# A change to a kernel

A Trainium2 kernel in Tile. Each change is traced through the code before it is run; then its result is given, and at the end why.

## The inputs

From the reference program:

~~~python
D_MODEL = 1024
BATCH = 1
SEQ = 512
DEPTH = 1
DEC_BATCH = 8
DEC_SEQ = 8
PAST_LEN = 4096
PAGE_SIZE = 128
N_META = 16
D_POOL = D_MODEL
POOL_WINDOWS = (2, 4, 8, 16)
N_POOL_GROUPS = len(POOL_WINDOWS)
POOL_GROUP_DIM = D_POOL // N_POOL_GROUPS
POOL_BUF = max(POOL_WINDOWS) - 1
D_INNER = 2 * D_MODEL
SSD_HEAD_DIM = 64
SSD_HEADS = D_INNER // SSD_HEAD_DIM
SSD_GROUPS = 4
HEADS_PER_GROUP = SSD_HEADS // SSD_GROUPS
D_STATE = 128
CONV_WIDTH = 4
CONV_DIM = D_INNER + 2 * SSD_GROUPS * D_STATE
CHUNK = 128
D_FF = 2816
FFN_CONV_WIDTH = 3
EPS = 1e-6
OFF_U = 0
OFF_Z = OFF_U + D_POOL
OFF_XBC = OFF_Z + D_INNER
OFF_DT = OFF_XBC + CONV_DIM
OFF_GA = OFF_DT + SSD_HEADS
OFF_GB = OFF_GA + D_MODEL
D_IN_TOTAL = OFF_GB + D_MODEL
kernel_name = 'hybrid_pool_ssd_convffn_step'
_first_inputs = setup_inputs
_narrow_inputs = setup_inputs
~~~

The reference program's inputs, by name, type and shape:

~~~text
x_prompt: float32 [1, 512, 1024]
x_sample: float32 [8, 8, 1024]
state_pool: float32 [1, 8, 15, 1024]
state_conv: float32 [1, 8, 3, 3072]
state_ssm: float32 [1, 8, 32, 64, 128]
state_ffn: float32 [1, 8, 2, 5632]
meta_tokens: float32 [16, 1024]
norm1_w: float32 [1, 1024]
w_in: float32 [1, 1024, 8224]
pool_w: float32 [1, 4, 256, 256]
pool_scale: float32 [1, 1024]
w_pool_out: float32 [1, 1024, 1024]
conv_w: float32 [1, 4, 3072]
conv_b: float32 [1, 3072]
dt_bias: float32 [1, 32]
a_log: float32 [1, 32]
d_skip: float32 [1, 32]
ssd_norm_w: float32 [1, 2048]
w_ssd_out: float32 [1, 2048, 1024]
w_o: float32 [1, 1024, 1024]
norm2_w: float32 [1, 1024]
w_up: float32 [1, 1024, 5632]
ffn_conv_w: float32 [1, 3, 5632]
ffn_conv_b: float32 [1, 5632]
w_down: float32 [1, 2816, 1024]
final_norm_w: float32 [1024]
~~~

## The kernel

This version passes the check below. Parts that the changes do not touch are left out, as marked.

~~~python
from contextlib import ExitStack
import concourse.bass as bass
import concourse.tile as tile
from concourse import mybir
from concourse.masks import make_identity
from concourse._compat import with_exitstack
F32 = mybir.dt.float32
F32R = mybir.dt.float32r
AF = mybir.ActivationFunctionType
ALU = mybir.AluOpType
NMETA, NP, NB, NJ = 16, 512, 8, 8
LP = NMETA + NP
NS = NB * NJ
T = LP + NS
A0 = 14
NA = T - A0
NY = T - NMETA
DM = 1024
KD = DM // 128
OFF_Z, OFF_X, OFF_B, OFF_C, OFF_DT, OFF_GA, OFF_GB = 1024, 3072, 5120, 5632, 6144, 6176, 7200
DFF = 2816
NF = DFF // 128
EPS = 1e-6
FULL = ((0, 296), (296, 592))
ALIVE = ((14, 304), (304, 592))
WBUFS = 2
PXB = 5
GHALF = ((0, 288), (288, 576))
CHUNKS = ((0, 128), (128, 128), (256, 128), (384, 128), (512, 80))
# ... lines 30 to 37 left out
):
    nc = tc.nc
    V, S, G, PE, DMA = nc.vector, nc.scalar, nc.gpsimd, nc.tensor, nc.sync
    cp = ctx.enter_context(tc.tile_pool(name="cp", bufs=1))
    wp = ctx.enter_context(tc.tile_pool(name="wp", bufs=1))
    ep = ctx.enter_context(tc.tile_pool(name="ep", bufs=1))
    sp = ctx.enter_context(tc.tile_pool(name="sp", bufs=1))
    pp = ctx.enter_context(tc.tile_pool(name="pp", bufs=1, space=bass.MemoryType.PSUM))
    dp = ctx.enter_context(tc.tile_pool(name="dp", bufs=1, space=bass.MemoryType.DRAM))
    count = [0]
    def nm(s):
        count[0] += 1
        return f"{s}{count[0]}"
    def slot(shape, dt=F32):
        return sp.tile(shape, dt, tag="T", bufs=9, name=nm("t"))
    def big(shape, dt=F32):
        return sp.tile(shape, dt, tag="S", bufs=20, name=nm("s"))
    def ext_tile(w=728):
        return ep.tile([128, w], F32, tag="ext", bufs=3, name=nm("ext"))
    def acc_tile(shape=(128, 620)):
        return ep.tile(list(shape), F32, tag="acc", bufs=3, name=nm("acc"))
    def tmp_tile(shape=(128, 512)):
        return ep.tile(list(shape), F32, tag="tmp", bufs=3, name=nm("tmp"))
    def mm_tile():
        return pp.tile([128, 512], F32, tag="mm", bufs=8 - PXB, name=nm("mm"))
    def px_tile():
        return pp.tile([128, 512], F32, tag="px", bufs=PXB, name=nm("px"))
    def f(ap):
        return ap.bitcast(F32)
    raws = {}
    def load_w(src, k0, kb, cols):
        key = (id(src), k0, kb, cols)
        if key not in raws:
            n = sum(w for _, w in cols)
            wr = wp.tile([128, 2048], F32, tag="wr", bufs=2, name=nm("wr"))[:, :kb * n].rearrange("p (k c) -> p k c", k=kb)
            o = 0
            for c, w in cols:
                DMA.dma_start(
                    out=wr[:, :, o:o + w],
                    in_=src[k0 * 128:(k0 + kb) * 128, c:c + w].rearrange("(k p) c -> p k c", p=128),
                )
                o += w
            if len(raws) == 2:
                del raws[next(iter(raws))]
            raws[key] = wr
        return raws[key]
    def split_w(wr, kb, n, spare=None):
        if spare:
            both = spare([128, 4, 128], F32R)
            wh, wl = both[:, 0:2, :], both[:, 2:4, :]
        else:
            wh = wp.tile([128, 8, 128], F32R, tag="wh", bufs=WBUFS, name=nm("wh"))
            wl = wp.tile([128, 8, 128], F32R, tag="wl", bufs=WBUFS, name=nm("wl"))
        S.activation(wh[:, :kb, :n], wr, AF.Copy)
        V.tensor_tensor(wl[:, :kb, :n], wr, f(wh[:, :kb, :n]), ALU.subtract)
        return wh, wl
    def mm3(o, w, k, m, act, a, b, first, last):
        (wh, wl), (hi, lo) = w, act
        PE.matmul(o, wl[:, k, :m], hi[:, a:b], start=first, stop=False)
        PE.matmul(o, wh[:, k, :m], hi[:, a:b], start=False, stop=False)
        PE.matmul(o, wh[:, k, :m], lo[:, a:b], start=False, stop=last)
    pend, due = [], []
    class Unit:
        def __init__(self, raw, at, kbs, acts, halves, post, n=128):
            self.raw, self.at, self.kbs, self.acts, self.halves, self.post, self.n = raw, at, kbs, acts, halves, post, n
            self.ws, self.k_outer, self.new, self.late, self.spare = None, False, mm_tile, False, big
            self.mate, self.mates = None, False
        def split(self):
            if self.ws is None:
                wr = self.raw() if callable(self.raw) else load_w(*self.raw)
                self.ws, k0 = [], 0
                for kb in self.kbs:
                    w = split_w(wr[:, k0:k0 + kb, self.at:self.at + self.n], kb, self.n, self.spare if kb == 2 else None)
                    self.ws += [(w, k) for k in range(kb)]
                    k0 += kb
                self.pss = []
        def product(self, halves=None, piece=None):
            acts, K = self.acts(), len(self.ws)
            if halves is None:
                halves = self.halves
            if not piece:
                self.pss += [self.new() for _ in halves]
            pss = self.pss[-len(halves):]
            cuts = [1] * K if self.k_outer else self.kbs
            k0 = 0
            if piece is not None:
                k0, cuts = sum(cuts[:piece]), cuts[piece:piece + 1]
            for kb in cuts:
                for (a, b), ps in zip(halves, pss):
                    for k in range(k0, k0 + kb):
                        w, i = self.ws[k]
                        mm3(ps[:self.n, :b - a], w, i, self.n, acts[k], a, b, k == 0, k == K - 1)
                k0 += kb
        def finish(self):
            for fn in due:
                fn()
            due.clear()
            now = pend[:]
            pend.clear()
            if self.late:
                due.append(lambda: self.post(self.pss))
            else:
                self.post(self.pss)
            due[:0] = [fn() for fn in now]
    def run(seq, nxt_units=()):
        units = [x for x in seq if isinstance(x, Unit)] + list(nxt_units)[:2]
        for u in units[:2]:
            u.split()
        i = 2
        for x in seq:
            if isinstance(x, Unit):
                if x.mate:
                    x.product(piece=0)
                    x.mate.product(piece=0)
                    x.product(piece=1)
                elif x.mates:
                    x.product(piece=1)
                else:
                    x.product()
                x.finish()
                if i < len(units):
                    units[i].split()
                i += 1
            else:
                x()
    def weave(units, steps):
        out, done = [], 0
        for i, u in enumerate(units):
            out.append(u)
            upto = (len(steps) * (i + 1)) // len(units)
            out += steps[done:upto]
            done = upto
        return out + steps[done:]
    def pairs(n, dt, new=big):
        return [new([128, 2, T], dt) for _ in range(n // 2)]
    def blk(tiles, k):
        return tiles[k // 2][:, k % 2, :]
    def inv_root(v4, tmp, out):
        S.activation(tmp, v4, AF.Sqrt)
        V.reciprocal(out, tmp)
        V.tensor_tensor(out, out, v4, ALU.mult)
        V.tensor_tensor(out, out, tmp, ALU.add)
        V.reciprocal(out, out)
    def load_x(c):
        xt = slot([128, DM])
        if c == 0:
            DMA.dma_start(out=xt[0:16, :], in_=meta_tokens[:, :])
            DMA.dma_start(out=xt[16:128, :], in_=x_prompt[0, 0:112, :])
        elif c < 4:
            DMA.dma_start(out=xt, in_=x_prompt[0, 128 * c - 16:128 * c + 112, :])
        else:
            DMA.dma_start(out=xt[0:16, :], in_=x_prompt[0, 496:512, :])
            DMA.dma_start(out=xt[16:80, :], in_=x_sample.rearrange("b j d -> (b j) d"))
        return xt
    n1r = slot([1, DM])
    DMA.dma_start(out=n1r, in_=norm1_w[0:1, :])
    xts = [load_x(0)]
    n1b = slot([128, DM])
    xts += [load_x(c) for c in range(1, 5)]
    ident = cp.tile([128, 128], F32, name="ident")
    make_identity(nc, ident)
    ones = cp.tile([128, 128], F32, name="ones")
    V.memset(ones, 1.0)
    eps4 = cp.tile([128, 2], F32, name="eps4")
    V.memset(eps4, EPS / 4)
    S.activation(eps4[:, 1:2], eps4[:, 0:1], AF.Sqrt)
    hnh, hnl = pairs(KD, F32R), pairs(KD, F32R)
    nv = cp.tile([128, 3, 8], F32, name="nv")
    POOLED, xin = (2, 4), list(xts)
    def tile_sq(c):
        q = CHUNKS[c][1]
        v, tmp = (nv[:q, i, c:c + 1] for i in range(2))
        S.activation(big([128, DM])[:q, :], xin[c][:q, :], AF.Square, accum_out=v)
        S.activation(tmp, v, AF.Sqrt, scale=0.25 / DM, bias=eps4[:q, 0:1])
    def tile_root(c):
        q = CHUNKS[c][1]
        v, tmp, r = (nv[:q, i, c:c + 1] for i in range(3))
        V.tensor_scalar(v, v, 0.25 / DM, EPS / 4, op0=ALU.mult, op1=ALU.add)
        V.reciprocal(r, tmp)
        V.scalar_tensor_tensor(r, r, v, tmp, op0=ALU.mult, op1=ALU.add)
        V.reciprocal(r, r)
    def tile_weight(c):
        q = CHUNKS[c][1]
        xw = big([128, DM])
        G.tensor_tensor(xw[:q, :], xts[c][:q, :], n1b[:q, :], ALU.mult)
        xts[c] = xw
    def tile_norm(c):
        q = CHUNKS[c][1]
        xt, r = xts[c][:q, :], nv[:q, 2, c:c + 1]
        if c in POOLED:
            S.activation(xt, xt, AF.Copy, scale=r)
        else:
            V.scalar_tensor_tensor(xt, xt, r, n1b[:q, :], op0=ALU.mult, op1=ALU.mult)
    turned = {}
    def tile_turn(c):
        q = CHUNKS[c][1]
        turned[c] = []
        for h in range(4):
            ps = px_tile().rearrange("p (k t) -> p k t", k=4)
            turned[c].append(ps)
            for k in range(2):
                PE.transpose(ps[:, k, :q], xts[c][:q, (2 * h + k) * 128:(2 * h + k + 1) * 128], ident[:q, :q])
    def tile_split(c):
        t0, q = CHUNKS[c]
        for h, ps in enumerate(turned[c]):
            hi, lo = hnh[h][:, :, t0:t0 + q], hnl[h][:, :, t0:t0 + q]
            S.activation(hi, ps[:, 0:2, :q], AF.Copy)
            V.tensor_tensor(lo, ps[:, 0:2, :q], f(hi), ALU.subtract)
    def spread_w():
        for u in range(2):
            ps = mm_tile()
            PE.matmul(ps, ones[0:1, :], n1r[:, 512 * u:512 * u + 512], start=True, stop=True)
            V.tensor_copy(n1b[:, 512 * u:512 * u + 512], ps)
    def warm_up(n):
        ps = mm_tile()
        for _ in range(n):
            PE.matmul(ps[:, 0:128], ones, ones, start=True, stop=True)
    hn = [(blk(hnh, k), blk(hnl, k)) for k in range(KD)]
    def in_units(cols, halves, post, n=128):
        out = []
        for i, c in enumerate(cols):
            if i % 2 == 0:
                two = cols[i:i + 2]
                if len(two) == 2 and two[1] == two[0] + 128:
                    load = ((two[0], 256),)
                else:
                    load = tuple((x, n) for x in two)
            out.append(Unit((w_in_m, 0, KD, load), 128 * (i % 2), [KD], lambda: hn, halves,
                            lambda pss, i=i: post(i, pss), n))
        return out
    def mat_units(src, k0, kbs, wide, acts, halves, post):
        out = []
        for m in range(KD):
            out.append(Unit((src, k0, sum(kbs), ((128 * wide * (m // wide), 128 * wide),)), 128 * (m % wide), kbs,
                            acts, halves, lambda pss, m=m: post(m, pss)))
        return out
    w_in_m, w_po_m, w_so_m, w_o_m, w_up_m, w_dn_m = (w[0] for w in (w_in, w_pool_out, w_ssd_out, w_o, w_up, w_down))
    plT = slot([128, 8, 124])
    prm = cp.tile([128, 8, 4], F32, name="prm")
    scT = cp.tile([128, 24, 29], F32, tag="feat", name="scT")
    rows = []
    def load_params():
        DMA.dma_start(out=o_sp[0, :, 0:7, :], in_=state_pool[0, :, 8:15, :])
        r = big([124, DM])
        DMA.dma_start(out=r[0:120, :], in_=state_pool[0].rearrange("b r c -> (b r) c"))
        DMA.dma_start(out=r[120:121, :], in_=pool_scale[0:1, :])
        DMA.dma_start(out=r[121:122, :], in_=norm2_w[0:1, :])
        DMA.dma_start(out=r[122:124, :], in_=ssd_norm_w[0].rearrange("(r c) -> r c", r=2))
        rows.append(r)
        for q in range(3):
            r = big([29, DM])
            cs = slice(q * DM, (q + 1) * DM)
            DMA.dma_start(out=r[0:24, :], in_=state_conv[0].rearrange("b r c -> (b r) c")[:, cs])
            DMA.dma_start(out=r[24:28, :], in_=conv_w[0, :, cs])
# ... lines 292 to 306 left out
    def pscale(k):
        return prm[:, k, 0:1]
    def n2w(k):
        return prm[:, k, 1:2]
    def ssdw(k):
        return prm[:, k % 8, 2 + k // 8:3 + k // 8]
    WD = 224
    TAIL = slice(128, WD)
    hv = cp.tile([32, 2], F32, name="hv")
    for i, src in enumerate((dt_bias, d_skip)):
        DMA.dma_start(out=hv[:, i:i + 1], in_=src[0].rearrange("(h o) -> h o", o=1))
    al = cp.tile([128, 1], F32, name="al")
    for c in range(4):
        DMA.dma_start(out=al[32 * c:32 * c + 32, :], in_=a_log[0].rearrange("(h o) -> h o", o=1))
    cumD = dp.tile([4, 32, 128], F32, name="cumD")
    cumDt = dp.tile([32, 96], F32, name="cumDt")
    ecumD = dp.tile([4, 32, 128], F32, name="ecumD")
    ecumDt = dp.tile([32, 96], F32, name="ecumDt")
    TK = cp.tile([128, 3, 160], F32, name="TK")
    ecp = cp.tile([128, 2, 32], F32, name="ecp")
    spr = cp.tile([128, 304], F32, name="spr")
# ... lines 328 to 333 left out
        xb, e, s, s2 = (wa[:, i, :WD] for i in range(4))
        G.memset(xb, 0.0)
        G.tensor_scalar(wa[:, 1, WD:WD + 1], al, -1.0, None, op0=ALU.mult)
        p0, p1 = pss
# ... lines 338 to 343 left out
        S.activation(ea, ea, AF.Exp, scale=-1.0)
# ... lines 345 to 347 left out
        xb, e, s, s2 = (wa[:, i, :WD] for i in range(4))
        V.tensor_scalar(s, e, 2.0, None, op0=ALU.add)
# ... lines 350 to 356 left out
        V.scalar_tensor_tensor(p, p, 1.0, s, op0=ALU.add, op1=ALU.mult)
        V.tensor_scalar(xb, xb, 0.0, None, op0=ALU.max)
        dt, da, cum, ecum = (wb[:, i, :WD] for i in range(4))
        V.scalar_tensor_tensor(dt, p, 2.0, xb, op0=ALU.mult, op1=ALU.add)
# ... lines 361 to 369 left out
        S.activation(ecum, cum, AF.Exp, scale=-1.0)
# ... lines 371 to 377 left out
        S.activation(dtw, dtw, AF.Exp, scale=-1.0)
        V.tensor_tensor(dtw, dtw, dt, ALU.mult)
        for d, dtl, src in ((cumD, cumDt, cum), (ecumD, ecumDt, ecum)):
# ... lines 381 to 387 left out
        for i, src in enumerate((cum, dt, dtw)):
# ... lines 389 to 417 left out
    cm = cp.tile([128, 128], F32, name="cm")
    G.memset(cm, 1.0)
    G.affine_select(out=cm, in_=cm, pattern=[[1, 128]], compare_op=ALU.is_ge, fill=0.0, base=0, channel_multiplier=-1)
    tm = cp.tile([96, 96], F32, name="tm")
    G.memset(tm, 1.0)
    G.affine_select(out=tm, in_=tm, pattern=[[1, 96]], compare_op=ALU.is_ge, fill=0.0, base=0, channel_multiplier=-1)
    G.affine_select(out=tm[:, 32:96], in_=tm[:, 32:96], pattern=[[-8, 8], [0, 8]], compare_op=ALU.is_ge, fill=0.0,
                    base=-32, channel_multiplier=1)
    bm = cp.tile([96, 4], F32, name="bm")
    b0 = bm[0:32, :]
    G.memset(b0, 1.0)
    G.affine_select(out=b0, in_=b0, pattern=[[-8, 4]], compare_op=ALU.is_ge, fill=0.0, base=0, channel_multiplier=1)
    G.affine_select(out=b0, in_=b0, pattern=[[8, 4]], compare_op=ALU.is_ge, fill=0.0, base=7, channel_multiplier=-1)
# ... lines 431 to 434 left out
    SEG = 15 + NJ
    W = 15 + LP + NB * SEG
    def u_post(k, pss, halves=FULL):
        p0, p1 = pss
        ext = ext_tile(W + 1)
# ... lines 440 to 470 left out
    def u_state():
        urow = slot([79, DM])
        for h in range(2):
            ps = px_tile()
            for k in range(4):
                PE.transpose(ps[:79, 128 * k:128 * k + 128], un[:, 4 * h + k, :], ident)
            S.activation(urow[:, 512 * h:512 * h + 512], ps[:79, :], AF.Copy)
        DMA.dma_start(out=o_pp[0, 0], in_=urow[0:15, :])
        for b in range(NB):
            DMA.dma_start(out=o_sp[0, b, 7:15, :], in_=urow[15 + 8 * b:23 + 8 * b, :])
    def pool_post(m, pss):
        if m % 2 == 0:
            plh.extend(pairs(2, F32R))
            pll.extend(pairs(2, F32R))
        for (a, b), ps in zip(ALIVE, pss):
            hi, lo = blk(plh, m)[:, a:b], blk(pll, m)[:, a:b]
            S.activation(hi, ps[:, :b - a], AF.Copy, scale=pscale(m))
            V.scalar_tensor_tensor(lo, ps[:, :b - a], pscale(m), f(hi), op0=ALU.mult, op1=ALU.subtract)
    pool_m = []
    def pool_load():
        for i in range(2):
            t = slot([128, 2, 2, 256])
            for e in range(2):
                DMA.dma_start(out=t[:, e], in_=pool_w[0, 2 * i + e].rearrange("(k p) c -> p k c", p=128))
            pool_m.append(t)
    pool_units = [
        Unit(lambda m=m: pool_m[m // 4][:, m // 2 % 2], 128 * (m % 2), [2],
             lambda g=m // 2: [(blk(dh, 2 * g + i), blk(dl, 2 * g + i)) for i in range(2)], ALIVE,
             lambda pss, m=m: pool_post(m, pss))
# ... lines 500 to 503 left out
    mAD = dp.tile([KD, 128, NA], F32, name="mAD")
    gAD = dp.tile([KD, 128, NA], F32, name="gAD")
    tbD = dp.tile([KD, 128, NA], F32, name="tbD")
    def ga_post(m, pss):
        t = acc_tile()
        for (a, b), ps in zip(ALIVE, pss):
            S.activation(t[:, a - A0:b - A0], ps[:, :b - a], AF.Tanh, scale=0.5)
        DMA.dma_start(out=gAD[m], in_=t[:, :NA])
    def a_post(m, pss):
        t = ext_tile()
        DMA.dma_start(out=t[:, :NA], in_=gAD[m])
        for (a, b), ps in zip(ALIVE, pss):
            v = t[:, a - A0:b - A0]
            V.scalar_tensor_tensor(v, v, 1.0, ps[:, :b - a], op0=ALU.add, op1=ALU.mult)
        DMA.dma_start(out=mAD[m], in_=t[:, :NA])
    def gb_post(m, pss):
        t = acc_tile()
        for (a, b), ps in zip(ALIVE, pss):
            S.activation(t[:, a - A0:b - A0], ps[:, :b - a], AF.Tanh, scale=0.5)
        DMA.dma_start(out=tbD[m], in_=t[:, :NA])
    ncv = []
    xs, bcs = [], []
    def rows_at(dst, R, K, n, kb):
        k0 = kb - kb % n
        m = min(n, K - k0)
        return dst[:, R * k0 + kb - k0:R * (k0 + m):m].rearrange("p (i r) -> p i r", i=9)
    def conv_unit(kb, pss, dst):
        p0, p1 = pss
        ext = ext_tile()
# ... lines 533 to 542 left out
        acc = acc_tile()
# ... lines 544 to 554 left out
    def conv_post(g, i, pss):
        if i == 0:
            bcs.append(big([128, 2, T]))
        if i == 2:
            xs.extend(pairs(4, F32))
        kb = (16 + g, 20 + g, 4 * g, 4 * g + 1, 4 * g + 2, 4 * g + 3)[i]
        conv_unit(kb, pss, bcs[g][:, i, :] if i < 2 else blk(xs, 4 * g + i - 2))
    def conv_units(g):
        cols = [OFF_B + 128 * g, OFF_C + 128 * g] + [OFF_X + 128 * (4 * g + i) for i in range(4)]
        return in_units(cols, FULL, lambda i, pss: conv_post(g, i, pss))
    def rows_out(src, R, K, n, outs):
        for i, k0 in enumerate(range(0, K, n)):
            m = min(n, K - k0)
            if i % 4 == 0:
                ps, rw = px_tile(), slot([R * n, 4, 128])
            cs = slice(128 * (i % 4), 128 * (i % 4) + 128)
            PE.transpose(ps[:R * m, cs], src[:, R * k0:R * (k0 + m)], ident)
            S.activation(rw[:R * m, i % 4], ps[:R * m, cs], AF.Copy)
            for r0, r, out in outs:
                DMA.dma_start(out=out[:, 128 * k0:128 * (k0 + m)].rearrange("r (k c) -> r k c", c=128),
                              in_=rw[r0 * m:(r0 + r) * m, i % 4])
    def conv_states():
        rows_out(ncv[0], 27, 24, 4, ((0, 3, o_pc[0, 0]), (3, 24, o_sc[0].rearrange("b r c -> (b r) c"))))
    def rows_of(state, b, hs):
        return state[0, b, hs].rearrange("h p n -> (h p) n").rearrange("(j q) n -> q j n", q=128)
    def ssd_steps(g):
        hs = slice(8 * g, 8 * g + 8)
        st = {}
        def bt(i):
            return bcs[g][:, i, :]
        def x_(j):
            return blk(xs, 4 * g + j)
        def x2_(i):
            return xs[2 * g + i]
        def begin():
            st["hT"] = cp.tile([128, 512], F32, tag="hT", bufs=2, name=nm("hT"))
        def local(c):
            t0, q = (LP - 32, 96) if c == 4 else CHUNKS[c]
            ts_ = slice(t0, t0 + q)
            B, C = bt(0), bt(1)
# ... lines 595 to 609 left out
            xb = ep.tile([96, 640], F32, tag="xb", bufs=1, name=nm("xb")) if c == 4 else xp[:, 512:1152]
# ... lines 611 to 632 left out
        def decays(c):
            nt = 16 if c == 4 else 128
            ecb = slot([128, 4, 128])
            src = (ecumDt[hs, 16:32] if c == 4 else ecumD[c, hs, :]).rearrange("(j e) t -> e j t", e=2)
            for e_ in range(2):
                DMA.dma_start(out=ecb[64 * e_:64 * e_ + 64, :, :nt], in_=src[e_:e_ + 1].to_broadcast([64, 4, nt]))
            return ecb
        def carry(c):
# ... lines 641 to 648 left out
            if c == 4:
                Bq = ep.tile([96, 128], F32, tag="b3", bufs=1, name=nm("b3"))
# ... lines 651 to 680 left out
        def sample_in(u):
            if u == 0:
                Cp = ep.tile([128, NB, 32], F32, tag="Cp", bufs=1, name=nm("Cp"))
# ... lines 684 to 688 left out
            for b in range(4):
                mm = PE.matmul(psI[32 * b:32 * b + 32, :], st["Cp"][:, 4 * u + b, :], hS[b // 2][:, b % 2, :], start=True, stop=True)
                tc.add_manual_dep(mm.ins, st["turned"].ins.name,
# ... lines 692 to 702 left out
        def sample_x(u):
            xb = st[4][2][32 + 32 * u:64 + 32 * u, :]
            XB = slot([96, 2, 512], F32R)
# ... lines 706 to 708 left out
            b3 = ep.tile([96, 128], F32R, tag="b3", bufs=1, name=nm("b3"))
# ... lines 710 to 716 left out
        def sample_out(u):
            h0s, XB = st["h0"], st["XB"]
            for j in range(4):
                psN = px_tile()
                PE.matmul(psN, XB[:, 0, 128 * j:128 * j + 128], XB[:, 1, :], start=True, stop=True)
                for i in range(2):
                    v = h0s[i][:, :, j, :]
                    for b in range(2):
                        S.activation(v[:, b], v[:, b], AF.Copy, scale=elS[:, 4 * u + 2 * i + b, 4 * g + j:4 * g + j + 1])
                    V.tensor_tensor(v, v, psN[:, 256 * i:256 * i + 256].rearrange("p (b n) -> p b n", b=2), ALU.add)
            for b in range(4):
                DMA.dma_start(out=rows_of(o_sh, 4 * u + b, hs), in_=h0s[b // 2][:, b % 2])
        def end():
            psH = px_tile()
            for j in range(4):
                PE.transpose(psH[:, 128 * j:128 * j + 128], st["hT"][:, 128 * j:128 * j + 128], ident)
            hO = tmp_tile()
            S.activation(hO, psH, AF.Copy)
            DMA.dma_start(out=rows_of(o_ph, 0, hs), in_=hO.rearrange("q (j n) -> q j n", j=4))
        def go(fn, *a):
            return lambda: fn(*a)
        def ahead(c):
            st["e", c] = decays(c)
# ... lines 740 to 751 left out
    def rnorm(sq, n, use):
        ps = px_tile()
        for c, a in enumerate(NC5):
            PE.matmul(ps[:116, c:c + 1], sq[:, a:a + 116], ones[:, 0:1], start=True, stop=True)
        w = ep.tile([116, 3, 8], F32, tag="rn", bufs=1, name=nm("rn"))
        v, tmp, r = (w[:, i, 0:5] for i in range(3))
        V.tensor_scalar(v, ps[:116, 0:5], 0.25 / n, EPS / 4, op0=ALU.mult, op1=ALU.add)
        inv_root(v, tmp, r)
        def spread():
            pa, pb = px_tile(), px_tile()
            for c in range(5):
                o = pb[:, 0:116] if c == 4 else pa[:, 116 * c:116 * c + 116]
                PE.transpose(o, r[:, c:c + 1].to_broadcast([116, 128]), ident[:116, :116])
            use(pa[:, 0:464], 0, 464)
            use(pb[:, 2:116], 464, NA)
        return spread
    sums = {}
    def square_sum(key, src):
        if key not in sums:
            sums[key] = ep.tile([128, NA], F32, tag="sqs", bufs=1, name=nm("sqs"))
            S.activation(sums[key], src, AF.Square)
        else:
            t = acc_tile()
            S.activation(t[:, :NA], src, AF.Square)
            G.tensor_tensor(sums[key], sums[key], t[:, :NA], ALU.add)
    yn = []
    def z_post(k, pss):
        v = blk(xs, k)
        t = acc_tile()
        for (a, b), ps in zip(ALIVE, pss):
            w = t[:, a - A0:b - A0]
            S.activation(w, ps[:, :b - a], AF.Tanh, scale=0.5)
            V.scalar_tensor_tensor(w, w, 1.0, ps[:, :b - a], op0=ALU.add, op1=ALU.mult)
        V.scalar_tensor_tensor(v[:, A0:T], t[:, :NA], 0.5, v[:, A0:T], op0=ALU.mult, op1=ALU.mult)
        square_sum(k // 4, v[:, A0:T])
        if k % 4 == 3:
            pend.append(lambda: y_norm(k // 4))
    def y_norm(g):
        def use(r, a, b):
            for i in range(4 * g, 4 * g + 4):
                w = blk(xs, i)[:, A0 + a:A0 + b]
                V.scalar_tensor_tensor(w, w, ssdw(i), r, op0=ALU.mult, op1=ALU.mult)
        return rnorm(sums[g], 512, use)
    def y_split(g):
        yh, yl = pairs(4, F32R), pairs(4, F32R, slot)
        for i in range(4):
            w = blk(xs, 4 * g + i)[:, A0:T]
            hi, lo = blk(yh, i)[:, A0:T], blk(yl, i)[:, A0:T]
            S.activation(hi, w, AF.Copy)
            V.tensor_tensor(lo, w, f(hi), ALU.subtract)
            yn.append((blk(yh, i), blk(yl, i)))
    EARLY = ((0, 256), (256, 592))
    WARM = 6
    dt_unit = in_units([OFF_DT], EARLY, dt_post, 32)[0]
    u_units = in_units([128 * i for i in range(8)], FULL, u_post)
    for u in u_units[0:2]:
        u.raw = w_in_m, 0, KD, ((u.raw[3][0][0] + u.at, 128),)
        u.at = 0
    u_units[0].post = lambda pss: u_post(0, pss, EARLY)
    G_ = [conv_units(g) for g in range(4)]
    a_units = mat_units(w_po_m, 0, [8], 2, lambda: [(blk(plh, k), blk(pll, k)) for k in range(KD)], ALIVE, a_post)
    ga = in_units([OFF_GA + 128 * i for i in range(8)], ALIVE, ga_post)
    gb = in_units([OFF_GB + 128 * i for i in range(8)], ALIVE, gb_post)
    z = in_units([OFF_Z + 128 * i for i in range(16)], ALIVE, z_post)
    first = [dt_unit, u_units[0]]
    with tc.manual_schedule():
# ... lines 818 to 832 left out
        tile_sq(3)
        first[0].split()
        tile_split(1)
        tile_norm(2)
        tile_weight(4)
        tile_root(3)
        first[0].new = first[1].new = mm_tile
        first[0].product(EARLY[0:1])
        tile_turn(2)
        first[1].split()
        load_params()
        tile_norm(3)
        tile_sq(4)
        tile_split(2)
        tile_turn(3)
        first[1].product(EARLY[0:1])
        tile_root(4)
        tile_split(3)
        tile_norm(4)
        tile_turn(4)
        tile_split(4)
        first[0].new = first[1].new = px_tile
        first[0].product(EARLY[1:2])
        u_units[1].split()
        first[1].product(EARLY[1:2])
    dt_unit.finish()
    params()
    u_units[0].finish()
    def mix(a, b):
        out = sorted([((i + 0.5) / len(a), 0, x) for i, x in enumerate(a)] + [((i + 0.5) / len(b), 1, x) for i, x in enumerate(b)],
                     key=lambda t: t[:2])
        return [x for _, _, x in out]
    seq = u_units[1:2] + [dt_chain] + u_units[2:5] + [dt_spread] + u_units[5:6] + [pool_load] + u_units[6:] + G_[0][:2] + [u_state] + mix(ga, pool_units) + G_[0][2:]
    seq += weave(a_units + G_[1], ssd_steps(0))
    seq += weave(mix(G_[2], z[0:4]), ssd_steps(1))
    seq += weave(mix(G_[3], z[4:8]), ssd_steps(2))
    seq += weave([*gb[:2], *z[8:12], *gb[2:5]], ssd_steps(3))
    seq += [lambda: conv_states(), z[12], z[13], lambda: y_split(0), z[14], lambda: y_split(1), z[15], lambda: y_split(2),
            gb[5], gb[6], gb[7], lambda: y_split(3)]
    mh, ml = [], []
    def merge_post(m, pss):
        if m % 2 == 0:
            mh.extend(pairs(2, F32R))
            ml.extend(pairs(2, F32R))
        mA, tb = ext_tile(), acc_tile()
        DMA.dma_start(out=mA[:, :NA], in_=mAD[m])
        DMA.dma_start(out=tb[:, :NA], in_=tbD[m])
        for (a, b), ps in zip(ALIVE, pss):
            v = tb[:, a - A0:b - A0]
            hi, lo = blk(mh, m)[:, a:b], blk(ml, m)[:, a:b]
            V.scalar_tensor_tensor(v, v, 1.0, ps[:, :b - a], op0=ALU.add, op1=ALU.mult)
            V.tensor_tensor(v, v, mA[:, a - A0:b - A0], ALU.add)
            S.activation(hi, v, AF.Copy)
            V.tensor_tensor(lo, v, f(hi), ALU.subtract)
    ffT = cp.tile([128, 44, 20], F32, tag="feat", name="ffT")
    def ff_params():
        for q in range(6):
            n = min(8, 44 - 8 * q)
            rows = big([20, DM])
            cs = slice(q * DM, q * DM + 128 * n)
            DMA.dma_start(out=rows[0:16, :128 * n], in_=state_ffn[0].rearrange("b r c -> (b r) c")[:, cs])
            DMA.dma_start(out=rows[16:19, :128 * n], in_=ffn_conv_w[0, :, cs])
            DMA.dma_start(out=rows[19:20, :128 * n], in_=ffn_conv_b[0:1, cs])
            ps = px_tile()[:, :160].rearrange("p (k r) -> p k r", k=8)
            for k in range(n):
                PE.transpose(ps[:, k, :], rows[:, 128 * k:128 * k + 128], ident[:20, :20])
            S.activation(ffT[:, 8 * q:8 * q + n, :], ps[:, :n, :], AF.Copy)
        G.tensor_scalar(ffT[:, 0:NF, 16:20], ffT[:, 0:NF, 16:20], 0.5, None, op0=ALU.mult)
    merge = mat_units(w_so_m, 0, [8, 8], 1, lambda: yn, ALIVE, merge_post)
    run(seq, merge)
    x2 = pairs(KD, F32, slot)
    x2h, x2l, xr = [], [], []
    xTs = []
    def x_turn(m):
        xT = acc_tile()
        pa, pb = px_tile(), px_tile()
        for c, (t0, q) in enumerate(CHUNKS):
            o = pb[:, :q] if c == 4 else pa[:, t0:t0 + q]
            PE.transpose(o, xr[c][:q, 128 * m:128 * m + 128], ident[:q, :q])
        S.activation(xT[:, 0:512], pa, AF.Copy)
        S.activation(xT[:, 512:592], pb[:, :80], AF.Copy)
        xTs.append(xT)
    def o_post(m, pss):
        if m % 2 == 0:
            x2h.extend(pairs(2, F32R))
            x2l.extend(pairs(2, F32R))
        xT = xTs.pop()
        v = blk(x2, m)
        for (a, b), ps in zip(ALIVE, pss):
            V.scalar_tensor_tensor(v[:, a:b], ps[:, :b - a], 0.5, xT[:, a:b], op0=ALU.mult, op1=ALU.add)
        hi, lo = blk(x2h, m)[:, A0:T], blk(x2l, m)[:, A0:T]
        S.activation(hi, v[:, A0:T], AF.Copy, scale=n2w(m))
        V.scalar_tensor_tensor(lo, v[:, A0:T], n2w(m), f(hi), op0=ALU.mult, op1=ALU.subtract)
        square_sum("n2", v[:, A0:T])
        if m + 1 < KD:
            x_turn(m + 1)
    o_units = mat_units(w_o_m, 0, [8], 2, lambda: [(blk(mh, k), blk(ml, k)) for k in range(KD)], ALIVE, o_post)
    o_units[0].k_outer = True
    run(merge[:2] + [ff_params] + merge[2:] + [lambda: xr.extend(load_x(c) for c in range(5))], o_units)
    x2s = []
    def x2_norm():
        return rnorm(sums["n2"], DM, lambda r, a, b: S.activation(rs2[:, a:b], r, AF.Copy))
    nff, rs2 = slot([128, 18 * 44]), slot([128, NA])
    LF = LP - A0
    WF = LF + 8 * NB
    H0 = ALIVE[0][1] - A0
    def ffn_conv(kb, pss):
        ext = ext_tile()
        smp = ext[:, LF:LF + 80].rearrange("p (b r) -> p b r", b=NB)
        G.tensor_copy(smp[:, :, 0:2], ffT[:, kb, 0:16].rearrange("p (b r) -> p b r", b=NB))
        V.tensor_tensor(ext[:, 0:H0], pss[0][:, :H0], rs2[:, 0:H0], ALU.mult)
        V.tensor_tensor(ext[:, H0:LF], pss[1][:, :LF - H0], rs2[:, H0:LF], ALU.mult)
        V.tensor_tensor(smp[:, :, 2:10], pss[1][:, LF - H0:NA - H0].rearrange("p (b j) -> p b j", b=NB),
                        rs2[:, LF:NA].rearrange("p (b j) -> p b j", b=NB), ALU.mult)
        G.tensor_copy(rows_at(nff, 18, 44, 7, kb),
                      ext[:, 512:602].rearrange("p (i r) -> p i r", i=9)[:, :, 0:2])
        acc = acc_tile()
        w = LF + 80 - 2
        S.activation(acc[:, 0:w], ext[:, 0:w], AF.Identity, scale=ffT[:, kb, 16:17], bias=ffT[:, kb, 19:20])
        for k in range(1, 3):
            V.scalar_tensor_tensor(acc[:, 0:w], ext[:, k:k + w], ffT[:, kb, 16 + k:17 + k], acc[:, 0:w],
                                   op0=ALU.mult, op1=ALU.add)
        return ext, acc, w
    def parts(ap):
        return ap[:, 0:NP], ap[:, 514:594].rearrange("p (b r) -> p b r", b=NB)[:, :, 0:8]
    gates = {}
    gh, gl = [], []
    def gate_post(j, pss):
        ext, acc, w = ffn_conv(j, pss)
        S.activation(ext[:, 0:w], acc[:, 0:w], AF.Tanh)
        V.scalar_tensor_tensor(ext[:, 0:w], ext[:, 0:w], 1.0, acc[:, 0:w], op0=ALU.add, op1=ALU.mult)
        gates[j] = ext
    def val_post(j, pss):
        if j % 2 == 0:
            gh.extend(pairs(2, F32R))
            gl.extend(pairs(2, F32R))
        _, acc, w = ffn_conv(NF + j, pss)
        t = gates.pop(j)
        for a, b in zip(parts(t), parts(acc)):
            V.tensor_tensor(a, a, b, ALU.mult)
        hi, lo = blk(gh, j)[:, :NY], blk(gl, j)[:, :NY]
        for a, h, l in zip(parts(t), (hi[:, 0:NP], hi[:, NP:].rearrange("p (b j) -> p b j", b=NB)),
                           (lo[:, 0:NP], lo[:, NP:].rearrange("p (b j) -> p b j", b=NB))):
            S.activation(h, a, AF.Copy)
            G.tensor_tensor(l, a, f(h), ALU.subtract)
    def ff_units(j0, nj):
        out = []
        for j in range(j0, j0 + nj):
            for o, post in ((0, gate_post), (NF, val_post)):
                c = 128 * (o + j - j % 2)
                out.append(Unit((w_up_m, 0, KD, ((c, 256),)), 128 * (j % 2), [KD], lambda: x2s, ALIVE,
                                lambda pss, j=j, post=post: post(j, pss)))
        return out
    def ff_states():
        rows_out(nff, 18, 44, 7, ((0, 2, o_pf[0, 0]), (2, 16, o_sf[0].rearrange("b r c -> (b r) c"))))
    fwb, yts = [], {}
    ssq = cp.tile([128, 5, 8], F32, name="ssq")
    G.memset(ssq, 1.0)
    LAST = ((0, 320), (320, 576))
    TILES = (((0, 128), (128, 128), (256, 64)), ((320, 128), (448, 128)))
    def down_post(m, halves, pss):
        v = blk(x2, m)
        for (a, b), ps in zip(halves, pss):
            o = v[:, NMETA + a:NMETA + b]
            V.tensor_tensor(o, o, ps[:, :b - a], ALU.add)
    def out_begin():
        fwb.append(big([128, DM]))
        DMA.dma_start(out=fwb[0], in_=final_norm_w.unsqueeze(0).to_broadcast([128, DM]))
    def out_block(h, m):
        v = blk(x2, m)
        ms = slice(128 * m, 128 * m + 128)
        if m == 0:
            yts[h] = [big([128, DM]) for _ in TILES[h]]
        for i, (t, n) in enumerate(TILES[h]):
            ps = px_tile()[:n, :128]
            PE.transpose(ps, v[:, NMETA + t:NMETA + t + n], ident)
            junk = tmp_tile()
            S.activation(junk[:n, :128], ps, AF.Square, accum_out=ssq[:n, 3 * h + i, m:m + 1])
            V.tensor_tensor(yts[h][i][:n, ms], ps, fwb[0][:n, ms], ALU.mult)
    rf = cp.tile([128, 3, 8], F32, name="rf")
    def out_half(h):
        cs = slice(3 * h, 3 * h + len(TILES[h]))
        v, tmp, r = (rf[:, i, cs] for i in range(3))
        V.tensor_reduce(v, ssq[:, cs, :], axis=mybir.AxisListType.X, op=ALU.add)
        V.tensor_scalar(v, v, 0.25 / DM, EPS / 4, op0=ALU.mult, op1=ALU.add)
        inv_root(v, tmp, r)
        for i, (t, n) in enumerate(TILES[h]):
            r = rf[:n, 2, 3 * h + i:3 * h + i + 1]
            for u in range(2):
                y = yts[h][i][:n, 512 * u:512 * u + 512]
                if i == 1:
                    S.activation(y, y, AF.Copy, scale=r)
                else:
                    V.tensor_scalar(y, y, r, None, op0=ALU.mult)
            y = yts[h][i]
            q = min(n, NP - t)
            if q > 0:
                DMA.dma_start(out=o_yp[0, t:t + q, :], in_=y[:q, :])
            if q < n:
                DMA.dma_start(out=o_ys.rearrange("b j d -> (b j) d"), in_=y[q:n, :])
    def down_units(j0, kbs, halves):
        return mat_units(w_dn_m, j0, kbs, 1, lambda: [(blk(gh, j0 + k), blk(gl, j0 + k)) for k in range(sum(kbs))], halves,
                         lambda m, pss: down_post(m, halves, pss))
    up = ff_units(0, 12)
    x_turn(0)
    run(o_units, up)
    x2s += [(blk(x2h, k), blk(x2l, k)) for k in range(KD)]
    pend.append(x2_norm)
    up[0].late, up[1].new, up[0].k_outer = True, px_tile, True
    down0 = down_units(0, [6, 6], GHALF)
    last = down_units(12, [8, 2], LAST)
    last[0].mate, last[1].mates, last[1].new = last[1], True, px_tile
    seq = up + down0 + ff_units(12, 10) + [out_begin, last[0]]
    for m in range(1, 6):
        seq += [last[m], *([ff_states] if m == 2 else []), lambda m=m: out_block(0, m - 1), lambda m=m: out_block(1, m - 1)]
    run(seq, last[6:])
    S.activation(eps4[:, 1:2], ssq[:, 0, 0:1], AF.Sqrt)
    last[7].split()
    for h in range(2):
        for m in (6, 7):
            u = last[m]
            u.product(LAST[h:h + 1])
            down_post(m, LAST[h:h + 1], u.pss[h:])
            if m == 7:
                out_block(h, 6)
                out_block(h, 7)
                out_half(h)
            elif h == 0:
                out_block(0, 5)
                out_block(1, 5)
_INS = ['x_prompt', 'x_sample', 'state_pool', 'state_conv', 'state_ssm', 'state_ffn', 'meta_tokens', 'norm1_w', 'w_in',
        'pool_w', 'pool_scale', 'w_pool_out', 'conv_w', 'conv_b', 'dt_bias', 'a_log', 'd_skip', 'ssd_norm_w', 'w_ssd_out',
        'w_o', 'norm2_w', 'w_up', 'ffn_conv_w', 'ffn_conv_b', 'w_down', 'final_norm_w']
_OUTS = [(1, 512, 1024), (8, 8, 1024), (1, 1, 15, 1024), (1, 1, 3, 3072), (1, 1, 32, 64, 128), (1, 1, 2, 5632),
         (1, 8, 15, 1024), (1, 8, 3, 3072), (1, 8, 32, 64, 128), (1, 8, 2, 5632)]
def kernel(**inputs):
    import numpy as _np
    import concourse.bacc as _bacc
    from concourse.bass_utils import run_bass_kernel_spmd as _run
    nc = _bacc.Bacc("TRN2", target_bir_lowering=False, num_devices=1)
    arrays, args = {}, []
    for name in _INS:
        a = _np.ascontiguousarray(inputs[name])
        arrays[f"in_{name}_dram"] = a
        args.append(nc.dram_tensor(f"in_{name}_dram", a.shape, mybir.dt.from_np(a.dtype), kind="ExternalInput").ap())
    for i, shape in enumerate(_OUTS):
        args.append(nc.dram_tensor(f"out_{i}_dram", shape, F32, kind="ExternalOutput").ap())
    with tile.TileContext(nc) as tc:
        hybrid_step(tc, *args)
    r = _run(nc, [arrays], core_ids=[0])
    return tuple(r.results[0][f"out_{i}_dram"] for i in range(len(_OUTS)))
~~~

## The check

Each version is built for the chip and then run in the instruction-level simulator with its race detector on. The run must end, and the outputs must be finite and agree with the reference within bounds. A version can fail by a data race, a semaphore race, a deadlock, NaN or inf, wrong values, a read of memory that it has not written, or a refusal by the build. The simulator fills memory that was never written with NaN and refuses most reads of bytes that still belong to an earlier tile. Tile gives a tile its slot at its first write; tiles of one tag take their slots in the order in which the code first writes them, while other ready work may be reordered; a deadlock over slots is found when the kernel is built. The race detector takes semaphore waits and drains, with what follows from them, as order. Queue order serves between TensorE's matmuls and transposes, except in the row-tile case below; on another engine it does not order a compute instruction's write after an earlier compute instruction's read, whatever the distance. It also counts as data races, when nothing orders them, two engines on one PSUM bank and 32-partition quadrant, reads included; two matmuls from different row tiles of one tiling mode into one bank and quadrant; and two Pool instructions in which different Q7 cores both read or both write the same 16 partitions, the cores being counted from each operand's start partition. A wait on an engine's compute instruction covers its earlier compute instructions. Most reads of SBUF or PSUM bytes last written under another tensor's name are refused, padding included.

## Change 1, to the kernel above

~~~diff
--- before.py
+++ after.py
@@ -139,6 +139,66 @@
             else:
                 self.post(self.pss)
             due[:0] = [fn() for fn in now]
+    SEVEN = (("S3", "T3", 0, True), ("A11", "B11", 1, True), ("S1", "N1", 2, True), ("A22", "T4", 0, False),
+             ("S2", "N2", 1, False), ("S4", "B22", 2, False), ("A12", "B21", 3, True))
+    class Parts:
+        def __init__(self, key, nxt):
+            self.key, self.nxt, self.of, self.banks = key, nxt, None, None
+        def get(self, name):
+            if self.of is None:
+                wr, n = load_w(*self.key), self.key[2]
+                a11, a12 = wr[:, 0:n:2, 0:128], wr[:, 1:n:2, 0:128]
+                a21, a22 = wr[:, 0:n:2, 128:256], wr[:, 1:n:2, 128:256]
+                s1, s2, s4 = (tmp_tile((128, 4, 128))[:, :n // 2, :] for _ in range(3))
+                G.tensor_tensor(s1, a21, a22, ALU.add)
+                G.tensor_tensor(a21, a11, a21, ALU.add)
+                G.tensor_tensor(s2, s1, a11, ALU.add)
+                G.tensor_tensor(s4, s2, a12, ALU.add)
+                self.of = dict(A11=a11, A12=a12, A22=a22, S1=s1, S2=s2, S3=a21, S4=s4)
+                if self.nxt:
+                    load_w(*self.nxt)
+            return self.of[name]
+    class Two(Unit):
+        def __init__(self, prods):
+            Unit.__init__(self, None, 0, None, None, None, None)
+            self.prods = prods
+        def split(self):
+            if self.ws is None:
+                self.ws = []
+                wh = wp.tile([128, 2, 4, 128], F32R, tag="wh", bufs=WBUFS, name=nm("wh"))
+                wl = wp.tile([128, 2, 4, 128], F32R, tag="wl", bufs=WBUFS, name=nm("wl"))
+                for i, (parts, (name, *_), *_) in enumerate(self.prods):
+                    src = parts.get(name)
+                    n = src.shape[1]
+                    S.activation(wh[:, i, :n], src, AF.Copy)
+                    V.tensor_tensor(wl[:, i, :n], src, f(wh[:, i, :n]), ALU.subtract)
+                    self.ws.append(((wh[:, i], wl[:, i]), n))
+        def product(self, halves=None, piece=None):
+            for (parts, (_, act, bank, fresh), acts, new, post), (w, n) in zip(self.prods, self.ws):
+                if parts.banks is None:
+                    parts.banks = {}
+                if fresh:
+                    parts.banks[bank] = new(bank)
+                ps = parts.banks[bank]
+                for k in range(n):
+                    hi, lo = acts(k)[act]
+                    mm3(ps[:, :hi.shape[1]], w, k, 128, (hi, lo), 0, hi.shape[1], fresh and k == 0, k == n - 1)
+                post(bank, fresh, ps)
+        def finish(self):
+            for fn in due:
+                fn()
+            due.clear()
+            now = pend[:]
+            pend.clear()
+            due[:0] = [fn() for fn in now]
+    def seven_units(src, k0, kb, mps, acts, post, after=None):
+        keys = [(src, k0, kb, ((256 * mp, 256),)) for mp in mps]
+        prods = []
+        for i, (mp, key) in enumerate(zip(mps, keys)):
+            parts = Parts(key, keys[i + 1] if i + 1 < len(keys) else after)
+            new = (lambda b: px_tile()) if i % 2 == 0 else (lambda b: px_tile() if b == 3 else mm_tile())
+            prods += [(parts, pr, acts, new, lambda b, fr, ps, mp=mp: post(mp, b, fr, ps)) for pr in SEVEN]
+        return [Two(prods[i:i + 2]) for i in range(0, len(prods), 2)]
     def run(seq, nxt_units=()):
         units = [x for x in seq if isinstance(x, Unit)] + list(nxt_units)[:2]
         for u in units[:2]:
@@ -929,10 +989,12 @@
     o_units = mat_units(w_o_m, 0, [8], 2, lambda: [(blk(mh, k), blk(ml, k)) for k in range(KD)], ALIVE, o_post)
     o_units[0].k_outer = True
     run(merge[:2] + [ff_params] + merge[2:] + [lambda: xr.extend(load_x(c) for c in range(5))], o_units)
-    x2s = []
+    x2s, rs2 = [], []
     def x2_norm():
-        return rnorm(sums["n2"], DM, lambda r, a, b: S.activation(rs2[:, a:b], r, AF.Copy))
-    nff, rs2 = slot([128, 18 * 44]), slot([128, NA])
+        spread = rnorm(sums["n2"], DM, lambda r, a, b: S.activation(rs2[0][:, a:b], r, AF.Copy))
+        rs2.append(ep.tile([128, NA], F32, tag="sqs", bufs=1, name=nm("sqs")))
+        return spread
+    nff = slot([128, 18 * 44])
     LF = LP - A0
     WF = LF + 8 * NB
     H0 = ALIVE[0][1] - A0
@@ -940,10 +1002,10 @@
         ext = ext_tile()
         smp = ext[:, LF:LF + 80].rearrange("p (b r) -> p b r", b=NB)
         G.tensor_copy(smp[:, :, 0:2], ffT[:, kb, 0:16].rearrange("p (b r) -> p b r", b=NB))
-        V.tensor_tensor(ext[:, 0:H0], pss[0][:, :H0], rs2[:, 0:H0], ALU.mult)
-        V.tensor_tensor(ext[:, H0:LF], pss[1][:, :LF - H0], rs2[:, H0:LF], ALU.mult)
+        V.tensor_tensor(ext[:, 0:H0], pss[0][:, :H0], rs2[0][:, 0:H0], ALU.mult)
+        V.tensor_tensor(ext[:, H0:LF], pss[1][:, :LF - H0], rs2[0][:, H0:LF], ALU.mult)
         V.tensor_tensor(smp[:, :, 2:10], pss[1][:, LF - H0:NA - H0].rearrange("p (b j) -> p b j", b=NB),
-                        rs2[:, LF:NA].rearrange("p (b j) -> p b j", b=NB), ALU.mult)
+                        rs2[0][:, LF:NA].rearrange("p (b j) -> p b j", b=NB), ALU.mult)
         G.tensor_copy(rows_at(nff, 18, 44, 7, kb),
                       ext[:, 512:602].rearrange("p (i r) -> p i r", i=9)[:, :, 0:2])
         acc = acc_tile()
@@ -956,25 +1018,68 @@
     def parts(ap):
         return ap[:, 0:NP], ap[:, 514:594].rearrange("p (b r) -> p b r", b=NB)[:, :, 0:8]
     gates = {}
-    gh, gl = [], []
     def gate_post(j, pss):
         ext, acc, w = ffn_conv(j, pss)
         S.activation(ext[:, 0:w], acc[:, 0:w], AF.Tanh)
         V.scalar_tensor_tensor(ext[:, 0:w], ext[:, 0:w], 1.0, acc[:, 0:w], op0=ALU.add, op1=ALU.mult)
         gates[j] = ext
+    NH = NY // 2
+    gB, quad = {}, {}
+    def split_g(hi, lo, src, eng):
+        S.activation(hi, src, AF.Copy)
+        eng.tensor_tensor(lo, src, f(hi), ALU.subtract)
     def val_post(j, pss):
-        if j % 2 == 0:
-            gh.extend(pairs(2, F32R))
-            gl.extend(pairs(2, F32R))
         _, acc, w = ffn_conv(NF + j, pss)
-        t = gates.pop(j)
-        for a, b in zip(parts(t), parts(acc)):
-            V.tensor_tensor(a, a, b, ALU.mult)
-        hi, lo = blk(gh, j)[:, :NY], blk(gl, j)[:, :NY]
-        for a, h, l in zip(parts(t), (hi[:, 0:NP], hi[:, NP:].rearrange("p (b j) -> p b j", b=NB)),
-                           (lo[:, 0:NP], lo[:, NP:].rearrange("p (b j) -> p b j", b=NB))):
-            S.activation(h, a, AF.Copy)
-            G.tensor_tensor(l, a, f(h), ALU.subtract)
+        t, p, e = gates.pop(j), j // 2, j % 2
+        if e == 0:
+            quad[p] = slot([128, 4, NH])
+        qd = quad[p]
+        g = qd[:, 2 * e:2 * e + 2].rearrange("p h t -> p (h t)")
+        for o, a, b in zip((g[:, 0:NP], g[:, NP:].rearrange("p (b j) -> p b j", b=NB)), parts(t), parts(acc)):
+            V.tensor_tensor(o, a, b, ALU.mult)
+        lastp = p >= 8
+        if e == 0:
+            if lastp:
+                gB[p] = [big([128, 4, NH], F32R) for _ in range(4)]
+                split_g(gB[p][0][:, 0:2], gB[p][1][:, 0:2], qd[:, 0:2], G)
+            else:
+                new = slot if p % 4 == 3 else big
+                gB[p] = [new([128, 4, NH], F32R), new([128, 4, NH], F32R), big([128, 4, NH], F32R),
+                         gB[p - 1][3] if p % 2 else big([128, 4, NH], F32R)]
+                split_g(gB[p][2][:, 0], gB[p][2][:, 2], qd[:, 0], G)
+            return
+        del quad[p]
+        n1, n2 = t[:, 0:NH], t[:, NH:2 * NH]
+        t3, t4 = (acc[:, 0:NH], acc[:, NH:2 * NH]) if lastp else (qd[:, 1], acc[:, 0:NH])
+        o = 2 if lastp else 0
+        if lastp:
+            split_g(gB[p][0][:, 2:4], gB[p][1][:, 2:4], qd[:, 2:4], G)
+        else:
+            split_g(gB[p][0][:, 0:2], gB[p][1][:, 0:2], qd[:, 2:4], G)
+        V.tensor_tensor(n1, qd[:, 0], qd[:, 1], ALU.subtract)
+        V.scalar_tensor_tensor(n2, n1, -1.0, qd[:, 3], op0=ALU.mult, op1=ALU.subtract)
+        V.tensor_tensor(t3, qd[:, 3], qd[:, 1], ALU.subtract)
+        V.scalar_tensor_tensor(t4, n2, -1.0, qd[:, 2], op0=ALU.mult, op1=ALU.subtract)
+        ns = t[:, 0:2 * NH].rearrange("p (h t) -> p h t", h=2)
+        if lastp:
+            split_g(gB[p][2][:, 0:2], gB[p][3][:, 0:2], ns, V)
+            split_g(gB[p][2][:, 2:4], gB[p][3][:, 2:4], acc[:, 0:2 * NH].rearrange("p (h t) -> p h t", h=2), V)
+        else:
+            split_g(gB[p][0][:, 2:4], gB[p][1][:, 2:4], ns, V)
+            split_g(gB[p][2][:, 1], gB[p][2][:, 3], t3, V)
+            i = 2 * (p % 2)
+            split_g(gB[p][3][:, i], gB[p][3][:, i + 1], t4, V)
+    def g_ops(p):
+        a, b, c, d = gB[p]
+        if p >= 8:
+            at = dict(B11=(a, b, 0), B21=(a, b, 2), B22=(a, b, 3), N1=(c, d, 0), N2=(c, d, 1), T3=(c, d, 2), T4=(c, d, 3))
+            return {k: (h[:, i], l[:, i]) for k, (h, l, i) in at.items()}
+        i = 2 * (p % 2)
+        return dict(B21=(a[:, 0], b[:, 0]), B22=(a[:, 1], b[:, 1]), N1=(a[:, 2], b[:, 2]), N2=(a[:, 3], b[:, 3]),
+                    B11=(c[:, 0], c[:, 2]), T3=(c[:, 1], c[:, 3]), T4=(d[:, i], d[:, i + 1]))
+    def g_blk(j):
+        a, b = (x.rearrange("p (e h) t -> p e (h t)", e=2)[:, j % 2] for x in gB[j // 2][0:2])
+        return a, b
     def ff_units(j0, nj):
         out = []
         for j in range(j0, j0 + nj):
@@ -1030,27 +1135,43 @@
                 DMA.dma_start(out=o_yp[0, t:t + q, :], in_=y[:q, :])
             if q < n:
                 DMA.dma_start(out=o_ys.rearrange("b j d -> (b j) d"), in_=y[q:n, :])
-    def down_units(j0, kbs, halves):
-        return mat_units(w_dn_m, j0, kbs, 1, lambda: [(blk(gh, j0 + k), blk(gl, j0 + k)) for k in range(sum(kbs))], halves,
-                         lambda m, pss: down_post(m, halves, pss))
-    up = ff_units(0, 12)
+    def seven_post(mp, bank, fresh, ps):
+        to = {(0, True): ((3, ALU.subtract),), (1, True): ((0, ALU.add),), (2, True): ((3, ALU.subtract),),
+              (0, False): ((2, ALU.subtract),), (1, False): ((1, ALU.add), (2, ALU.subtract), (3, ALU.subtract)),
+              (2, False): ((1, ALU.add),), (3, True): ((0, ALU.add),)}
+        for c, op in to[bank, fresh]:
+            m, h = 2 * mp + c // 2, c % 2
+            o = blk(x2, m)[:, NMETA + NH * h:NMETA + NH * h + NH]
+            V.tensor_tensor(o, o, ps[:, :NH], op)
+    def down_sevens(p0, np_, mps, after=None):
+        return seven_units(w_dn_m, 2 * p0, 2 * np_, mps, lambda k: g_ops(p0 + k), seven_post, after)
+    def down_units(j0, kb, ms, halves):
+        return [Unit((w_dn_m, j0, kb, ((256 * (m // 2), 256),)), 128 * (m % 2), [kb], lambda: [g_blk(j0 + k) for k in range(kb)],
+                     halves, lambda pss, m=m: down_post(m, halves, pss)) for m in ms]
+    up = ff_units(0, 8)
     x_turn(0)
     run(o_units, up)
     x2s += [(blk(x2h, k), blk(x2l, k)) for k in range(KD)]
     pend.append(x2_norm)
     up[0].late, up[1].new, up[0].k_outer = True, px_tile, True
-    down0 = down_units(0, [6, 6], GHALF)
-    last = down_units(12, [8, 2], LAST)
-    last[0].mate, last[1].mates, last[1].new = last[1], True, px_tile
-    seq = up + down0 + ff_units(12, 10) + [out_begin, last[0]]
-    for m in range(1, 6):
-        seq += [last[m], *([ff_states] if m == 2 else []), lambda m=m: out_block(0, m - 1), lambda m=m: out_block(1, m - 1)]
-    run(seq, last[6:])
+    up2, up3 = ff_units(8, 8), ff_units(16, 6)
+    seq = up + up2[:1] + down_sevens(0, 4, range(4)) + up2[1:] + up3[:1] + down_sevens(4, 4, range(4)) + up3[1:] + [out_begin]
+    late = down_sevens(8, 2, [0]) + down_units(20, 2, [0, 1], GHALF)
+    for mp in range(1, 3):
+        late += down_sevens(8, 3, [mp])
+    last = down_units(16, 6, [6, 7], LAST)
+    for i, x in enumerate(late):
+        seq.append(x)
+        if i == 6:
+            seq.append(ff_states)
+        if i >= 8:
+            for m in {8: (0,), 9: (1,), 12: (2,), 13: (3,)}.get(i, ()):
+                seq += [lambda m=m: out_block(0, m), lambda m=m: out_block(1, m)]
+    run(seq, last)
     S.activation(eps4[:, 1:2], ssq[:, 0, 0:1], AF.Sqrt)
-    last[7].split()
     for h in range(2):
         for m in (6, 7):
-            u = last[m]
+            u = last[m - 6]
             u.product(LAST[h:h + 1])
             down_post(m, LAST[h:h + 1], u.pss[h:])
             if m == 7:
@@ -1058,8 +1179,9 @@
                 out_block(h, 7)
                 out_half(h)
             elif h == 0:
-                out_block(0, 5)
-                out_block(1, 5)
+                for k in (4, 5):
+                    out_block(0, k)
+                    out_block(1, k)
 _INS = ['x_prompt', 'x_sample', 'state_pool', 'state_conv', 'state_ssm', 'state_ffn', 'meta_tokens', 'norm1_w', 'w_in',
         'pool_w', 'pool_scale', 'w_pool_out', 'conv_w', 'conv_b', 'dt_bias', 'a_log', 'd_skip', 'ssd_norm_w', 'w_ssd_out',
         'w_o', 'norm2_w', 'w_up', 'ffn_conv_w', 'ffn_conv_b', 'w_down', 'final_norm_w']
~~~

### Trace

**Step 1. Hunks in order.**
- Hunk 1 adds `SEVEN`, `Parts`, `Two` and `seven_units`. It touches tags wr (2 slots), tmp (3), wh/wl (2), px (5) and mm (3), and it writes a21 in place in the raw weights.
- Hunk 2 moves rs2 from tag T to tag sqs (1 slot).
- Hunk 3 makes `ffn_conv` read `rs2[0]`.
- Hunk 4 replaces gh/gl with `quad` (tag T) and `gB` (tags S and T, [128,4,288]).
- Hunk 5 adds `seven_post`, changes `down_units`, and reorders the sequence with a `late` list and `out_block` calls inside it.
- Hunk 6 puts `out_block` 4 beside 5 after the first product of m=6.

**Step 2. Is the seven-product algebra right?**
The weight sums are s1=A21+A22, s3=A11+A21, s2=s1+A11, s4=s2+A12. The gate sums are N1=B11-B12, N2=B12-B11-B22, T3=B22-B12 and T4=-N2-B21.
- Bank 0 gives C22 -= s3T3, then C21 -= s3T3+A22T4.
- Bank 1 gives C11 += A11B11. After s2N2 is added, C12 gains it and C21 and C22 lose it.
- Bank 2 gives C22 -= s1N1, then C12 += s1N1+s4B22.
- Bank 3 gives C11 += A12B21.

Expanding C22 gives -A11B11-s2N2-s3T3-s1N1. Its B11 terms are -A11+s2-s1=0. Its B12 terms are -s2+s3+s1=A21, and its B22 terms are s2-s3=A22. The B11 terms of C21 are -A11+s2-A22=A21. The table is sound.

**Step 3. Does continuing a bank after its post break accumulation?**
`fresh and k == 0` is false for A22T4, so start is False. The Trainium skill's PSUM page says that last_mm has no effect and that a synchronised mid-group read is allowed. VectorE takes one PSUM input, `ps[:, :NH]`, 288 columns wide. On the chip this closes.

**Step 4. Can the in-place a21 be read again from the `raws` cache?**
The mutated keys are (0,8), (8,8), (16,4) at column 0, and (16,6) at columns 512 and 1024. The plain units use (20,2) at column 0 and (16,6) at column 1536. None coincide. Next-load eviction happens in `get`, and unit (6,7) reads A12 of the old part before the new part's `get`. This closes.

**Step 5. rs2 in the one sqs slot.**
`rnorm` issues its matmuls on `sums["n2"]` before rs2 is first written in `spread`. `due[:0]` puts spread ahead of the late post. This closes.

**Step 6. gB contents.**
For p<8, c[:,0]/c[:,2] hold B11, c[:,1]/c[:,3] hold T3, and d[:,i]/d[:,i+1] hold T4. a and b hold B21, B22, N1 and N2. All are written at e=0 or e=1 before the sevens. For p≥8, a and b hold all four blocks, which matches `g_blk`. `qd[:, 1]` is overwritten by t3 only after n1 has read it.

**Step 7. S and T slots.**
- S in the first up phase: x2h/x2l take 8, and p0 to p3 take 4+3+4+1=12, for a total of 20.
- S with p8 to p10: 12+8=20.
- S late: 12, plus fwb 1, spares 2 and yts 5, for 20.
- T: x2 takes 4, nff 1, quad 1 and gB[3] 2, for 8 of 9.

These fit.

**Step 8. Indices of `late`.**
`down_sevens(8,2,[0])` has 7 products in pairs, so units 0-3. The plain units are 4 and 5. mp=1 is 6-9 and mp=2 is 10-13. Units 9 and 13 hold the single product `("A12", "B21", 3, True)`. Blocks m=0 follow unit 8 and m=1 follow unit 9. The rows are complete by then.

**Step 9. Tag tmp around unit 8.**
`run` does product, finish, then `units[i].split()`, which is two ahead. After unit 8 it splits unit 10, the first of mp=2. That calls `parts.get("S3")`, which writes `s1, s2, s4 = (tmp_tile(...) ...)`, so all 3 tmp slots are taken. Unit 10 itself reads only S3 and A11. S1 is read by the split of unit 11 (emitted after unit 9), and S2 and S4 by the split of unit 12. Next in code come `out_block(0, 0)` and `out_block(1, 0)`, each with `junk = tmp_tile()`. Question: can a junk tile get a slot? Only after s1 has its last reader, the unit 11 split.

**Step 10. Can the unit 11 split run ahead of the blocked activation?**
Other ready work may be reordered, so this needs a resource check. The unit 11 split writes a new wh/wl, with `WBUFS = 2`. The two slots are held by unit 9 and unit 10. Tag order gives unit 11 a slot only after a holder ends.
- Unit 9 needs its own matmuls first.
- Unit 10's product opens banks 0 and 1 in px, after unit 9's bank in tag order.

So the split waits for unit 9's product.

**Step 11. Can unit 9's product run?**
It is fresh and its Parts has i=0, so `new` gives `px_tile()`. The px tiles first written between unit 8 and unit 9 are those of the two out_blocks. TILES[0] has 3 entries and TILES[1] has 2, so there are 5 tiles, and PXB is 5. Each is read by `S.activation(junk[:n, :128], ps, AF.Square, ...)`, which cannot be issued without a tmp slot. All five px slots stay held, and unit 9's bank is the sixth in order.

**Step 12. The cycle.**
Junk waits for s1's slot. s1 waits for the unit 11 split, which waits for a wh slot. That slot waits for unit 9's matmuls, which wait for a px slot, which waits for the junk activation. Reordering cannot break this, because each link is a slot held by a tile whose release depends on the next. mp=1's banks 0-2 are already free after unit 8 and do not help: the five transposes use exactly the available slots. mm tiles belong to another tag.

**Step 13. Remaining places.**
- ff_states after unit 6 uses px with banks 0 and 1 held: 2+2 of 5, with no tmp.
- The blocks after unit 12 come when all s readers have been emitted (the unit 12 split follows unit 10), so they are free.
- The final loop's `u.pss[h:]` and LAST cuts agree.
- The partly omitted functions do not bear on this cycle.

**Step 14. Weighing.**
The arithmetic and data coverage hold. The slot cycle of steps 9-12 is certain on every schedule that keeps tag order, and it is met when the kernel is built. The forecast is a deadlock.

Verdict before the run: it deadlocks (chance of passing: 6 in 100).

### Result

The version deadlocked.

~~~text
DeadlockException: Deadlock detected!
Tile px1664_13587 (needed by I-13588, InstMatmult from kernel.py::96) is waiting for a slot of tag 'px' of pool 'pp' (bufs=5); all of that tag's slots are held by px1652_13560, px1654_13565, px1656_13570, px1660_13577, px1662_13582.
Tile tmp1653_13562 (needed by I-13563, InstActivation from kernel.py::1115) is waiting for a slot of tag 'tmp' of pool 'ep' (bufs=3); all of that tag's slots are held by tmp1646_13546, tmp1647_13547, tmp1648_13548.
Tile wh1665_13598 (needed by I-13600, InstActivation from kernel.py::173) is waiting for a slot of tag 'wh' of pool 'wp' (bufs=2); all of that tag's slots are held by wh1641_13516, wh1643_13542.
If the tiles on a line above must be live at the same time, raise bufs= for their tag or give some of them another tag.
  line 1202, in kernel: with tile.TileContext(nc) as tc:
~~~

## Why change 1 failed

Another version passed the same check. Against the failing version (the hunks that bear on the fault; 4 others are left out):

~~~diff
--- before.py
+++ after.py
@@ -1111,7 +1106,7 @@
         for i, (t, n) in enumerate(TILES[h]):
             ps = px_tile()[:n, :128]
             PE.transpose(ps, v[:, NMETA + t:NMETA + t + n], ident)
-            junk = tmp_tile()
+            junk = ext_tile()
             S.activation(junk[:n, :128], ps, AF.Square, accum_out=ssq[:n, 3 * h + i, m:m + 1])
             V.tensor_tensor(yts[h][i][:n, ms], ps, fwb[0][:n, ms], ALU.mult)
     rf = cp.tile([128, 3, 8], F32, name="rf")
~~~

The message names three tags, each waiting for the next.

- **tmp:** after the product of late unit 8, `run` splits unit 10. Its `Parts.get` writes `s1, s2, s4 = (tmp_tile((128, 4, 128))...)`, the three slots held by tmp1646 to tmp1648. `out_block(0, 0)` and `out_block(1, 0)` follow with `junk = tmp_tile()`; tmp1653 is the first junk and waits.
- **px:** the transposes of the two blocks, 3 + 2 tiles, fill the five px slots. Each is read by the `S.activation(junk...)` that cannot start. Unit 9's bank 3 (px1664) is the sixth.
- **wh:** the next reader of s1 is unit 11's split (wh1665). Both wh slots belong to unit 9 (wh1641) and unit 10 (wh1643), and unit 9's matmul has no bank.

The deciding rule comes from the message and the stated check: tiles of a tag get slots in code order, and a slot is freed only after its tile's last use.

The repair's `junk = ext_tile()` removes the tmp link and cures the cycle, because the last `ffn_conv` has already been emitted and no gate tile remains in `gates`. The four hunks left out are not printed, so nothing is claimed about them here. In the original kernel `junk = tmp_tile()` was harmless because no weight sums lived in tmp.

On a chip. The build stops while the instructions are being ordered, so no program exists and nothing reaches a chip.

The trace in hindsight. The forecast was right. Steps 9 to 12 decided it, and the message confirms every link: three tmp holders, five px holders, two wh holders, and px1664 as the sixth px tile.

Step 4 is false in its columns. "(16,6) at columns 512 and 1024" should be 256 and 512, since the key uses `256 * mp` with mp 1 and 2. "(16,6) at column 1536" should be 768, from `256 * (m // 2)` with m 6 and 7. Its conclusion, that no mutated key is reused, stands.

The algebra of step 2 recounts correctly. No deciding step rested on left-out lines. The result settles the slot cycle; it does not test the values or the late S total (not run in this version).

To carry over. When a change puts long-lived tiles into a tag that short-lived scratch already uses, list in code order which tiles come between their first write and last reader, and check whether that reader itself waits for slots, here wh and px, held behind the scratch.
